# A change to a kernel

A Trainium2 kernel in raw Bass. Each change is traced through the code before it is run; then its result is given, and at the end why.

## The inputs

From the reference program:

~~~python
D_MODEL = 1024
BATCH = 1
SEQ = 1024
DEPTH = 2
DEC_BATCH = 8
DEC_SEQ = 1
PAST_LEN = 1024
PAGE_SIZE = 128
N_A_LAYERS = DEPTH // 2
N_B_LAYERS = DEPTH - N_A_LAYERS
D_RNN = D_MODEL
LRU_HEADS = 8
LRU_BLOCK = D_RNN // LRU_HEADS
LRU_CONV_W = 4
LRU_C = 8.0
N_HEADS = 16
HEAD_DIM = 64
N_KV_HEADS = 4
GROUP = N_HEADS // N_KV_HEADS
Q_WIDTH = N_HEADS * HEAD_DIM
L_CMP = 32
D_CMP = 16
CMP_HIDDEN = 128
L_SEL = 64
TOP_N = 8
WINDOW = 512
Q_BLOCK = 128
ROT_DIM = HEAD_DIM // 4
ROPE_THETA = 500000.0
N_KV_SLOTS = 4
D_FF = 3 * D_MODEL
FFN_CONV_W = 3
N_MOD = 6
EPS = 1e-6
NEG_INF = -1e30
FORCED_SCORE = 1e6
kernel_name = 'hawk_nsa_yoco_decode_step'
~~~

The reference program's inputs, by name, type and shape:

~~~text
x_prompt: float32 [1, 1024, 1024]
x_sample: float32 [8, 1, 1024]
c_prompt: float32 [1, 1024]
c_sample: float32 [8, 1024]
cache_nsa_kv: float32 [80, 128, 4, 4, 64]
page_table: int32 [8, 8]
state_nsa_win: float32 [8, 512, 2, 4, 64]
state_lru_h: float32 [1, 8, 1024]
state_lru_conv: float32 [1, 8, 3, 1024]
state_ffn_conv: float32 [2, 8, 2, 6144]
w_mod: float32 [2, 1024, 6144]
b_mod: float32 [2, 6144]
g_norm: float32 [2, 4, 1024]
w_lru_in: float32 [1, 1024, 2048]
b_lru_in: float32 [1, 2048]
w_lru_conv: float32 [1, 4, 1024]
b_lru_conv: float32 [1, 1024]
w_lru_gate: float32 [1, 2, 8, 128, 128]
b_lru_gate: float32 [1, 2, 1024]
lru_lambda: float32 [1, 1024]
w_lru_out: float32 [1, 1024, 1024]
g_kv: float32 [1024]
w_mod_kv: float32 [1024, 2048]
b_mod_kv: float32 [2048]
w_kv: float32 [1024, 1536]
pe_cmp: float32 [2, 32, 64]
w_cmp1: float32 [2, 2048, 128]
b_cmp1: float32 [2, 128]
w_cmp2: float32 [2, 128, 64]
w_nsa_qg: float32 [1, 1024, 1072]
w_nsa_out: float32 [1, 1024, 1024]
w_ffn_in: float32 [2, 1024, 6144]
w_ffn_conv: float32 [2, 3, 6144]
b_ffn_conv: float32 [2, 6144]
w_ffn_out: float32 [2, 3072, 1024]
~~~

## The kernel

This version passes the check below. Parts that the changes do not touch are left out, as marked.

~~~python
import numpy as np
import concourse.bass as bass
from concourse import mybir
F32 = mybir.dt.float32
F32R = mybir.dt.float32r
I32 = mybir.dt.int32
ALU = mybir.AluOpType
ACT = mybir.ActivationFunctionType
AXX = mybir.AxisListType.X
ds = bass.ds
P = 128
D = 1024
KT = D // P
NPR = 1024
NS = 8
TOK = NPR + NS
# ... lines 17 to 23 left out
PAIRS = 4
CHUNKS = FT // PAIRS
LRU_W = 4
EPS = 1e-6
QT = NPR // P
# ... lines 29 to 32 left out
PAGES = 8
# ... lines 34 to 44 left out
PLACE = {slot: n for n, slot in enumerate(SLOTS)}
# ... lines 46 to 57 left out
def rolled(eng, first, last, body):
    body(first)
    if last - first == 2:
        body(first + 1)
    elif last - first > 2:
        with eng.Fori(first + 1, last) as i:
            body(i)
def build(nc, a, o):
# ... lines 66 to 90 left out
    ts = sb("ts", [P, KT, NS])
# ... lines 92 to 107 left out
    def view(name, region, shape, dt=F32, at_byte=0):
        assert at_byte + 4 * int(np.prod(shape[1:])) <= REG * 5
        return sb(name, shape, dt, offset=reg[region] + at_byte)
    def pack(names, region):
        out, off = {}, 0
        for n, shape, dt in names:
            out[n] = view(n, region, shape, dt, off)
# ... lines 115 to 117 left out
    X = view("X", 4, [P, KT, TOK])
    HA = [view("hA_hi", 1, [P, KT, TOK], F32R), view("hA_lo", 2, [P, KT, TOK], F32R)]
    SS = [view("s_hi", 0, [P, KT, TOK], F32R), view("s_lo", 3, [P, KT, TOK], F32R)]
    HB = [view("hB_hi", 2, [P, KT, WIDE], F32R), view("hB_lo", 3, [P, KT, WIDE], F32R)]
    OS = [view("o_lo", 2, [P, KT, TOK], F32R), view("o_hi", 3, [P, KT, TOK], F32R)]
    XQ = view("xq", 4, [P, KT * TOK + 16])
    QR = XQ[:, 0:KT * TOK].rearrange("p (k t) -> p k t", t=TOK)
    Y = view("gelu_y", 3, [P, KT, TOK])
    O1 = view("O1", 1, [P, KT, TOK])
    O0 = view("O0", 0, [P, KT, TOK])
    G = [view("g_hi", 1, [P, PAIRS, TOK], F32R), view("g_lo", 1, [P, PAIRS, TOK], F32R, REG // 2)]
    mw = [view(f"mw{i}", 1 + i // 2, [P, 4, 1024], F32, i % 2 * 16384) for i in range(4)]
    mrow = view("mrow", 3, [P, 4, 512])
    cT = view("cT", 3, [P, KT * NC], F32, 8192)
    def norm_bufs(region):
        return pack([(f"{n}_{region}", [P, TOK], F32) for n in ("sq0", "sq1", "t0", "t1", "h0", "h1")], region)
    NB = {r: norm_bufs(r) for r in (0, 1, 2)}
    WX = [(view(f"wx_hi{r}", r, [P, 1024], F32R, 16640), view(f"wx_lo{r}", r, [P, 1024], F32R, 20736)) for r in range(2)]
    F = pack([("ua", [P, WIDE + 2], F32), ("ub", [P, WIDE + 2], F32), ("wsum", [P, 48], F32), ("bq", [P, 2], F32), ("za", [P, TOK], F32), ("zb", [P, TOK], F32),
              ("gel", [P, TOK], F32), ("g32", [P, TOK], F32), ("fst", [P, 48, 2, NS], F32),
              ("fsc", [P, 48, NS], F32), ("utail", [P, 48, 10], F32)], 4)
    L = pack([("lu", [P, TOK + 3], F32), ("uc", [P, TOK], F32), ("hs", [P, TOK], F32), ("tr", [P, TOK], F32),
              ("ti", [P, TOK], F32), ("lq", [P, TOK], F32), ("am", [P, TOK], F32), ("gw", [P, 256], F32),
              ("lst", [P, KT, 3, NS], F32), ("lh0", [P, KT, NS], F32), ("lsc", [P, KT, NS], F32),
              ("ltail", [P, KT, 11], F32), ("hlast", [P, KT, NC], F32)], 4)
    def kvbuf(name, shape, dt, off):
        return view(name, 0, shape, dt, off)
    K2 = [kvbuf("k2_k", [P, 8, 4, 64], F32, 0), kvbuf("k2_v", [P, 8, 4, 64], F32, 8192)]
    KH = [kvbuf("k_sel", [P, 2, NPR], F32, 16384), kvbuf("k_win", [P, 2, NPR], F32, 24576)]
    VT = [kvbuf("v_sel", [P, QT, 256], F32, 49152), kvbuf("v_win", [P, QT, 256], F32, 57344)]
    kb = [kvbuf(f"kb{i}", [P, WIDE], F32, 33024 + 4192 * i) for i in range(2)]
    kx = kvbuf("kx", [P, WIDE], F32, 33024 + 2 * 4192)
    perm = kvbuf("perm", [P, P], F32, 65536)
    aw = [wbase]
    def awbuf(name, shape, dt=F32):
        ap = sb(name, shape, dt, offset=aw[0])
        aw[0] += (4 * int(np.prod(shape[1:])) + 31) // 32 * 32
        assert aw[0] <= wbase + 24576
        return ap
    selm = awbuf("selm", [P, 4, QT, 16])
    gtok = awbuf("gtok", [P, QT, 48])
    gsmp = awbuf("gsmp", [NS, 48])
    wmask = awbuf("wmask", [P, 640])
    pt = [awbuf(f"pt{i}", [P, 2, 512]) for i in range(2)]
    mt2 = [view("mt2_even", 3, [P, 2, NPR]), view("mt2_odd", 3, [P, 2, NPR], F32, 8192)]
    qpk, qsw = kvbuf("qpk", [P, TOK], F32, 33024), kvbuf("qsw", [P, TOK], F32, 33024 + 4192)
# ... lines 164 to 169 stand in the diff
    C = pack([("w1k", [P, 16, P], F32), ("w1v", [P, 16, P], F32), ("w2", [P, 2, 64], F32), ("pe", [P, 64], F32),
              ("hid", [P, 2, 4, 64], F32), ("kc", [P, 2, 2, 64], F32), ("vc", [P, 2, P], F32),
              ("cadd", [P, QT, 64], F32), ("cmul", [P, QT, 64], F32), ("m1", [P, QT, 16], F32), ("m2", [P, QT, 16], F32),
              ("im0", [P, 2, 64], F32), ("im", [P, 2, 2, 4, 16], F32), ("top", [P, 8, 8], F32), ("im2", [P, 2, 4, 16], F32), ("imt", [P, 2, 2, 64], F32),
              ("cm", [P, 8], F32), ("cs", [P, 8], F32), ("ct", [P, 4, P], F32)], 3)
    C["b1c"] = misc[:, 6:8]
    OC = view("oc", 2, [P, KT, TOK])
    vall = view("vall", 0, [P, NS, PAGES, 256])
    sbuf_s = [view(f"pages{i}", 3 + i, [P, PAGES, 768]) for i in range(2)]
    skw = [view(f"kwin{i}", 3 + i, [P, 2, 512], F32, 24576) for i in range(2)]
    vwin = view("vwin", 3, [P, NS, 4, 256])
    pT = view("pT", 4, [P, 13, P])
    pnT = view("pnT", 4, [NS, 2, P], F32, 13 * 512)
    s_s = view("s_s", 4, [P, 1025], F32, 28672)
    wo_raw = view("wo_raw", 4, [P, 1024], F32, 8192)
    WO = (view("wo_hi", 4, [P, 1024], F32R, 12288), view("wo_lo", 4, [P, 1024], F32R, 16384))
    spot = [at[0]]
    at[0] = wbase + 24576
    def run_of(start, limit, items):
        off = start
        out = []
        for n, shape, dt in items:
            out.append(sb(n, shape, dt, offset=off))
            off += (4 * int(np.prod(shape[1:])) + 31) // 32 * 32
        assert off <= limit, (off, limit)
        return out
    (sw1k, sw2, sE, kcs, s_c, s_hm, s_smp, sg48, sgate, snm, ssum, sim_, stop_, sim2, ssel, pnew, ptab) = run_of(
        spots["rms"], spots["rms"] + 3 * 4128,
        [("sw1k", [P, 16, P], F32), ("sw2", [P, 2, 64], F32), ("sE", [NS, P], F32), ("kcs", [P, 2, 63], F32), ("s_c", [P, 64], F32),
         ("s_hm", [P, 16], F32), ("s_smp", [P, NS], F32), ("sg48", [P, 3, 16], F32), ("sgate", [P, 3], F32), ("snm", [P, 3], F32),
         ("ssum", [P, 3], F32), ("sim_", [P, 17], F32), ("stop_", [P, 8], F32), ("sim2", [P, 17], F32), ("ssel", [P, 17], F32),
         ("pnew", [P, 2, NS], F32), ("ptab", [1, NS * PAGES], I32)])
    aw0 = wbase
    vcs, qp0, qp1 = run_of(aw0 + 3776, aw0 + 16384, [("vcs", [P, NS, 256], F32), ("qpad0", [P, NS, 2, 32], F32),
                                                     ("qpad1", [P, NS, 2, 32], F32)])
    sw1v = sb("sw1v", [P, 16, P], offset=aw0 + 16384)
    qpad = [qp0, qp1]
    shid = sb("shid", [P, 2, 4, 64], offset=aw0)
    s_w = sb("s_w", [P, 513], offset=aw0 + 3776 + 2 * 8192)
    PA = nc.alloc_psum_tensor("PA", [P, NCH, 512], F32).ap()
    PB = nc.alloc_psum_tensor("PB", [P, NCH, 512], F32).ap()
    both = nc.alloc_psum_tensor("PCD", [P, 2, 512], F32).ap()
    PC, PD = both[:, 0, :], both[:, 1, :]
    PS = [PA, PB]
    S = {}
    def sem(n):
        if n not in S:
            S[n] = nc.alloc_semaphore(n)
        return S[n]
# ... lines 219 to 254 left out
    def add_bias(dve, d0, n, src, folded):
        t = d0 + FIRST
        dst = modT[:, t:t + n, :] if isinstance(d0, int) else modT[:, ds(t, n), :]
        bias = vec[:, t:t + n] if isinstance(d0, int) else vec[:, ds(t, n)]
        dve.wait_ge(sem("md_fold"), folded)
        dve.tensor_tensor(dst, src.rearrange("p (q c) -> p q c", c=NC), bias.unsqueeze(2).broadcast_to([P, n, NC]),
# ... lines 261 to 267 left out
    def mod_load(sp, p, tiles=mt):
        after(sp, sem("md_rows"), p)
        t = p * 2 + FIRST
        src = a["mw"][t:t + 2] if isinstance(p, int) else a["mw"][ds(t, 2)]
        sp.dma_start(tiles, src.rearrange("t p n -> p t n")).then_inc(sem("mt_in"), 16)
# ... lines 273 to 295 left out
    def square(act, n, k, src):
# ... lines 297 to 299 left out
        act.activation(c3(out) if src.ndim == 3 else out, src, ACT.Square).then_inc(sem("nsq_ready"), 1)
# ... lines 301 to 334 left out
    def ffn_act(act, l):
        E0, D0, t0 = FFN_EV[l], FFN_DONE[l], (T_FFN0, T_FFN1)[l]
        act.wait_ge(sem("x_spill"), (64, 192)[l])
        def pair(c, p, mod):
            n = c * PAIRS + (p + FT * l)
            for b, u in enumerate(("ua", "ub")):
# ... lines 341 to 365 left out
    def ffn_dve(dve, l):
# ... lines 367 to 386 left out
        def conv(c, p, n, f):
            for b, (u, z) in enumerate(((F["ua"], F["za"]), (F["ub"], F["zb"]))):
# ... lines 389 to 391 left out
                last = isinstance(c, int) and c == CHUNKS - 1 and p == PAIRS - 1 and b == 1
                if last:
# ... lines 394 to 418 left out
                if not last:
# ... lines 420 to 445 left out
        def sums_out(c, first):
            for n in range(KT):
                dve.wait_ge(sem("tile_done"), c * 16 + (D0 + 10 + n + 1 if not (first == "last") else D0 + 8 + n + 1))
                ps = PS[(D0 + n) % 2][:, :, 0:CH]
                dst = c3(O0[:, n, :])
                dve.tensor_tensor(dst, dst, ps, ALU.add).then_inc(sem("sum_out"), 1)
                if first == "last" and n >= 2:
                    acc_add(dve, (3, 7)[l], n - 1)
            if first == "last":
# ... lines 455 to 479 left out
        sums_out(CHUNKS - 1, "last")
        dve.drain()
    def ffn_pe(pe, tile, norm_tiles, l):
        t0 = (T_FFN0, T_FFN1)[l]
        E0, V0, D0 = FFN_EV[l], 48 * l, FFN_DONE[l]
        def products(ws, ps, acts, k, w0, first, last):
            whi, wlo = w_hi[ws], w_lo[ws]
            for n, (w, x) in enumerate(((whi, acts[0]), (whi, acts[1]), (wlo, acts[0]))):
                for c in range(NCH):
                    mm = pe.matmul(PS[ps][:, c, 0:CH], w[:, w0:w0 + P], x[:, k, c * CH:(c + 1) * CH],
                                   start=(first and n == 0), stop=(last and n == 2))
# ... lines 491 to 624 left out
    def kv_dve(dve):
# ... lines 626 to 637 left out
        def used(n):
            kind, t = n // 2, n % 2
            if kind < 2:
                for half in range(2):
                    for par in range(2):
                        src = kb[n % 2][half * 64:half * 64 + 64, 0:NPR].rearrange("p (n m two) -> p m n two", m=8, two=2)
                        cp = dve.tensor_copy(K2[kind][par * 64:par * 64 + 64, :, 2 * t + half, :], src[:, :, :, par])
                cp.then_inc(sem("kb_used"), 1)
# ... lines 646 to 677 left out
        dve.tensor_tensor(ts, X[:, :, NPR:TOK], msamp(7), ALU.mult)
# ... lines 679 to 690 left out
    def edge_hi(dve, shift):
        dve.tensor_copy(HB[0][:, :, NPR:TOK], ts)
# ... lines 693 to 695 left out
    def edge_lo(dve, shift):
        dve.tensor_tensor(HB[1][:, :, NPR:TOK], ts, HB[0][:, :, NPR:TOK].bitcast(F32), ALU.subtract)
# ... lines 698 to 716 left out
    def q_hi(act, first, last):
        for k in range(first, last):
# ... lines 719 to 744 left out
    def gates_pe(pe):
        pe.wait_ge(sem("gate_tanh"), 1)
        for i in range(QT):
# ... lines 748 to 763 left out
    def q_dve(dve):
# ... lines 765 to 775 left out
        dve.tensor_copy(ts, QR[:, :, NPR:TOK]).then_inc(sem("ts_kept"), 1)
# ... lines 777 to 781 left out
        dve.tensor_scalar(flat(gtok), PC[:, 0:QT * 48], 0.5, 0.5, ALU.mult, ALU.add)
        dve.tensor_scalar(gsmp, PD[0:NS, 0:48], 0.5, 0.5, ALU.mult, ALU.add).then_inc(sem("gates_ready"), 1)
        dve.drain()
    def compress_pe(pe, kv, first, last):
        out = PB[:, kv, 0:260].rearrange("p (g c) -> p g c", c=65)
        for m in range(first, last):
# ... lines 788 to 797 left out
    def stage_c_pe(pe):
# ... lines 799 to 824 left out
        def scores(u):
            t, i = u // QT, u % QT
            if u >= 2:
                pe.wait_ge(sem("sc_read"), u - 1)
            for r in range(4):
                mm = pe.matmul(blocks(PA[:, u % 2, r * P:(r + 1) * P], i), QR[:, t * 4 + r, i * P:(i + 1) * P],
# ... lines 831 to 842 left out
        for u in range(16):
            t = u // QT
# ... lines 845 to 867 left out
    def stage_c_act(act):
# ... lines 869 to 877 left out
        def exps(u):
            sc = blocks(pbuf[u % 2][:, 0:512], u % QT)
# ... lines 880 to 882 left out
        for u in range(16):
            t, i = u // QT, u % QT
# ... lines 885 to 926 left out
    def stage_c_dve(dve):
        dve.wait_ge(sem("cmp_mm"), 4)
        for half in range(2):
            hs = slice(64 * half, 64 * half + 64)
            cp = dve.tensor_copy(C["kc"][hs, :, half, 0:63], PA[hs, 0, 0:126].rearrange("p (t n) -> p t n", n=63))
        cp.then_inc(sem("cmp_ready"), 1)
# ... lines 933 to 936 left out
        def masked(u):
            i = u % QT
# ... lines 939 to 942 left out
        def highest(u):
            dve.tensor_reduce(C["cm"], blocks(PA[:, u % 2, :], u % QT), AXX, ALU.max)
        def lowered(u):
            i = u % QT
# ... lines 947 to 959 left out
        for u in range(16):
            t, i = u // QT, u % QT
# ... lines 962 to 985 left out
            if u == 0:
                dve.wait_ge(sem("cmp_mm"), 6)
                for half in range(2):
                    vs = slice(64 * half, 64 * half + 63)
                    cp = dve.tensor_copy(C["vc"][vs, :, 64 * half:64 * half + 64],
                                         PB[vs, 2, 0:128].rearrange("p (t n) -> p t n", n=64))
                cp.then_inc(sem("cmp_ready"), 1)
# ... lines 993 to 1011 left out
            if u % 4 < 2 and u >= 4:
                drop_four(dve, (u - 4) // QT, (u - 4) % QT // 4 * 4, u % 4)
# ... lines 1014 to 1024 left out
        elif step == 1:
            dve.tensor_tensor(qsw, qsw, sinT, ALU.mult)
        else:
            dve.tensor_tensor(qpk, qpk, qsw, ALU.add).then_inc(sem("q_turned"), 1)
        dve.drain()
    def pack_out(sp, t):
        sp.wait_ge(sem("q_scaled"), 4 * (t + 1))
        four = slice(4 * t, 4 * t + 4)
        for h in range(2):
            sp.dma_start(q_dram[0].rearrange("(n h d) c -> h d n c", h=2, d=16)[h][:, four],
                         QR[64 * h:64 * h + 16, four]).then_inc(sem("qpk_out"), 16)
            for half in range(2):
                to = q_dram[1].rearrange("(n h a d) c -> h a d n c", h=2, a=2, d=8)[h][1 - half][:, four]
                sp.dma_start(to, QR[64 * h + 8 * half:64 * h + 8 * half + 8, four]).then_inc(sem("qpk_out"), 16)
    def tables_in(sp):
        sp.wait_ge(sem("kb_rotated"), 4)
        for dst, src in ((cosT, a["cos_packed"]), (sinT, a["sin_packed"])):
            sp.dma_start(dst, src).then_inc(sem("qpk_in"), 16)
    def pack_in(sp, t):
        if t == 0:
            sp.wait_ge(sem("kb_used"), 12)
            sp.wait_ge(sem("kb_out0"), 16 * 6)
            sp.wait_ge(sem("kb_out1"), 16 * 6)
        else:
            sp.wait_ge(sem("qpk_turned0"), 16)
        sp.wait_ge(sem("qpk_out"), 16 * 6 * (t + 1))
        for i, dst in enumerate((qpk, qsw)):
            sp.dma_start(dst, q_dram[i][t * P:(t + 1) * P]).then_inc(sem("qpk_in"), 16)
    def turned_out(act, t):
        act.wait_ge(sem("q_turned"), t + 1)
        act.dma_start(q_dram[2][t * P:(t + 1) * P], qpk).then_inc(sem(f"qpk_turned{t}"), 16)
    def turned_back(act, t):
        act.wait_ge(sem(f"qpk_turned{t}"), 16)
        act.wait_ge(sem("sc_done"), 8 * (t + 1))
        act.wait_ge(sem("ts_kept"), 1)
# ... lines 1060 to 1066 stand in the diff
    GROUPS, LAST_GROUP, FIRST_GROUP, UNIT_END, SLOT, EVICTED = [], [], [], [], [], []
    _pos, _owner = 0, [None] * RING
    for _j, (_r, _t, _i) in enumerate(BLOCKS):
        _tiles = []
        for _b in range(2):
            _kt = branch_tiles(_i, _b)
            if _pos + len(_kt) > RING:
                _pos = 0
            SLOT.append(_pos)
            _tiles += [(_b, _k, _pos + _n) for _n, _k in enumerate(_kt)]
            _pos += len(_kt)
            UNIT_END.append(None)
        FIRST_GROUP.append(len(GROUPS))
        for _p in range(0, len(_tiles), 4):
            _g = _tiles[_p:_p + 4]
            EVICTED.append(max([_owner[_x] + 1 for _, _, _x in _g if _owner[_x] is not None], default=0))
            for _b, _k, _x in _g:
                _owner[_x] = len(GROUPS)
                UNIT_END[2 * _j + _b] = len(GROUPS)
            GROUPS.append((_j, _g))
        LAST_GROUP.append(len(GROUPS) - 1)
    NG = len(GROUPS)
    NU = 2 * len(BLOCKS)
    def runs(g, split_diagonal):
        j, tiles = GROUPS[g]
        i = BLOCKS[j][2]
        out = []
        for n, (b, k, x) in enumerate(tiles):
            if out and out[-1][0] == b and not (split_diagonal and b == 0 and k == i):
                out[-1][4] += 1
            else:
                out.append([b, k, x, n, 1])
        return out
    def att_pe(pe):
        pe.wait_ge(sem("sc_read"), 16)
        pe.wait_ge(sem("ct_ready"), 16)
        pe.wait_ge(sem("oc_done"), 16)
        pe.wait_ge(sem("md_add"), 18)
# ... lines 1105 to 1111 stand in the diff
                for half in range(2):
                    hs = slice(64 * half, 64 * half + 64)
                    mm = pe.matmul(PS[half][:, g % 2, n * P:(n + w) * P], QR[hs, r + 4 * t, i * P:(i + 1) * P],
                                   KH[b][hs, t, k * P:(k + w) * P], start=True, stop=True, skip_group_check=True)
            mm.then_inc(sem("s_done"), 1)
        def transposes(g):
            j, tiles = GROUPS[g]
            pe.wait_ge(sem("p_ready"), 2 * (2 * j + tiles[-1][0]) + 2)
            after(pe, sem("pt_ready"), g)
            for half in range(2):
                for n, (b, k, x) in enumerate(tiles):
                    for e in range(2):
                        q = slice(64 * e, 64 * e + 64)
                        c = (half * len(tiles) + n) * 64
                        mm = pe.transpose(PCD[e][:, c:c + 64], ring[half][q, x * P:(x + 1) * P], ident[q, q])
            mm.then_inc(sem("t_done"), 1)
        def values(g):
            j, tiles = GROUPS[g]
            r, t, i = BLOCKS[j]
            if g == FIRST_GROUP[j]:
                after(pe, sem("oc_added"), j - 1)
            pe.wait_ge(sem("pt_ready"), g + 1)
            for n, (b, k, x) in enumerate(tiles):
                for half in range(2):
                    mm = pe.matmul(PS[j % 2][64 * half:64 * half + 64, 2, 0:P],
                                   VT[b][:, k, t * P + 64 * half:t * P + 64 * half + 64],
                                   flat(pt[g % 2])[:, (half * len(tiles) + n) * P:(half * len(tiles) + n + 1) * P], start=(b == 0 and k == 0),
                                   stop=(b == 1 and k == i), skip_group_check=True)
            mm.then_inc(sem("pv_done"), 1)
        for s in range(NG + LAG + 1):
            if 0 <= s - LAG < NG:
                transposes(s - LAG)
            if s < NG:
                scores(s)
            if 0 <= s - LAG - 1:
# ... lines 1147 to 1151 left out
    def att_act(act):
# ... lines 1153 to 1157 left out
        def exps(u):
            n = len(branch_tiles(BLOCKS[u // 2][2], u % 2)) * P
            for half in range(2):
                act.wait_ge(sem("max_done"), 2 * UNIT_END[u] + half + 1)
                p = ring[half][:, SLOT[u] * P:SLOT[u] * P + n]
                act.activation(p, p, ACT.Exp, bias=nmx[:, u % 16, half:half + 1], scale=-1.0,
                               accum_out=psm[:, u % 16, half:half + 1]).then_inc(sem("exp_done"), 1)
        for s in range(NG + LAG):
            if 0 <= s - LAG:
                copy_out(s - LAG)
            for u in range(NU):
                if UNIT_END[u] == s - 1:
                    exps(u)
        act.drain()
    def att_dve(dve):
        def maxima(g):
            j, tiles = GROUPS[g]
            r, t, i = BLOCKS[j]
            dve.wait_ge(sem("s_done"), g + 1)
            for half in range(2):
                if half == 0:
                    after(dve, sem("t_done"), EVICTED[g])
                    dve.memset(dmark, 0.0)
                for b, k, x, n, w in runs(g, True):
                    ps, pb = PS[half][:, g % 2, n * P:(n + w) * P], ring[half][:, x * P:(x + w) * P]
                    nm = nmx[:, (2 * j + b) % 16, half:half + 1]
                    first = 3e38 if k == branch_tiles(i, b)[0] else nm
                    if b == 0 and k < i:
                        v3 = lambda ap: ap.rearrange("p (j k) -> p j k", k=64)
                        m = selm[:, 2 * t + half, i, 2 * k:2 * (k + w)].unsqueeze(2).broadcast_to([P, 2 * w, 64])
                        mx = dve.tensor_tensor_reduce(v3(pb), v3(ps), m, -SCALE, first, ALU.add, ALU.min, nm)
                    else:
                        c0 = 640 - (i + 1 - k) * P
                        mx = dve.tensor_tensor_reduce(pb, ps, wmask[:, c0:c0 + w * P], -SCALE, first, ALU.add, ALU.min, nm)
                    dve.drain()
                mx.then_inc(sem("max_done"), 1)
        def add(j):
            r, t, i = BLOCKS[j]
# ... lines 1196 to 1201 stand in the diff
                    dve.wait_ge(sem("exp_done"), 2 * (u + 1))
                    dve.reciprocal(psm[:, u % 16, :], psm[:, u % 16, :]).then_inc(sem("sum_inverted"), 1)
            if s == 10:
                rank_four(dve, 1, 4)
            if s in (12, 14):
                drop_four(dve, 1, 4, (s - 12) // 2)
            if s - LAG - 2 in LAST_GROUP:
                add(LAST_GROUP.index(s - LAG - 2))
            if s < NG:
                maxima(s)
        dve.drain()
    def stage_c_pool(pool):
        for u in range(16):
            t, i = u // QT, u % QT
            pb = pbuf[u % 2]
            pool.wait_ge(sem("pc_done"), u + 1)
            if u >= 2:
                pool.wait_ge(sem("ctr_done"), u - 1)
            if i < 2:
                pool.memset(pb[:, 512:1024], 0.0)
                pool.drain()
            pool.tensor_tensor(blocks(pb[:, 512:1024], i), blocks(pb[:, 0:512], i),
                               gtok[:, i, t * 8:t * 8 + 8].unsqueeze(2).broadcast_to([P, 8, seen(i)]), ALU.mult).then_inc(sem("pg_ready"), 1)
    def att_pool(pool):
        for u in range(NU):
            r, t, i = BLOCKS[u // 2]
            b = u % 2
            n = len(branch_tiles(i, b)) * P
            pool.wait_ge(sem("sum_inverted"), u + 1)
            pool.tensor_tensor(pmark, zero[0:1], zero[0:1], ALU.add)
            for half in range(2):
                gate = 16 + (2 * b + t) * 8 + 2 * r + half
                p = ring[half][:, SLOT[u] * P:SLOT[u] * P + n]
                pool.tensor_scalar(p, p, gtok[:, i, gate:gate + 1], psm[:, u % 16, half:half + 1],
                                   ALU.mult, ALU.mult).then_inc(sem("p_ready"), 1)
# ... lines 1237 to 1239 left out
    FILL = (PAGES + 1) * 16
    def new_rows(pe, s, b, out, rhs_of):
        q = s // 2
        for t in range(2):
            mm = pe.matmul(out, qpad[b][:, s, t, :], rhs_of(t), start=(s % 2 == 0 and t == 0), stop=(s % 2 == 1 and t == 1),
# ... lines 1245 to 1248 left out
    def smp_pe(pe):
        pe.wait_ge(sem("oc_added"), 64)
        pe.wait_ge(sem("smp_in"), 16 * 7)
        def rows(bank, c0, n, s):
            q = 32 * (s // 2)
            return bank[q:q + 32, c0:c0 + n]
# ... lines 1255 to 1260 left out
        for s in range(NS + 1):
            if s < NS:
                big = sbuf_s[s % 2]
                pe.wait_ge(sem(f"page_in{s % 2}"), FILL * (s // 2 + 1))
# ... lines 1265 to 1267 left out
                for kv in range(2):
                    for m in range(16):
                        rhs = big[:, :, kv * 256 + (m % 8) * 32:kv * 256 + (m % 8) * 32 + 32].rearrange("p j (g b) -> p j g b", b=8)
                        dst = out[kv][:, :, 1:65] if m < 8 else out[kv][:, :, 0:64]
                        mm = pe.matmul(dst.rearrange("p g (j b) -> p j g b", b=8), (sw1k if kv == 0 else sw1v)[:, m, :],
# ... lines 1273 to 1287 left out
            if s < NS:
                for t in range(2):
                    keys = [(PB[:, 0, :], s // 2, skw[s % 2][:, t, :])]
                    keys += [(PA[:, c, :], turned(s // 2, c), big[:, 4 * c:4 * c + 4, 512 + t * P:512 + (t + 1) * P]) for c in range(2)]
                    for bank, q, rhs in keys:
                        mm = pe.matmul(bank[32 * q:32 * q + 32, :], qpad[1][:, s, t, :], rhs, start=(s % 2 == 0 and t == 0),
# ... lines 1294 to 1327 left out
        pe.wait_ge(sem("vall_in"), 16 * NS * PAGES)
        pe.wait_ge(sem("pT_half"), 1)
        pe.wait_ge(sem("pT_ready"), 1)
        for k in range(PAGES):
            value_rows(k, lambda cs: pT[:, k, cs], lambda s: vall[:, s, k, :], False, False)
        value_rows(0, lambda cs: pnT[:, 0, cs], lambda s: v_new[0:NS, 0, :], False, True).then_inc(sem("so_mm"), 1)
    def out_first(pe):
        whi, wlo = WO
        def terms(k, c):
            for n, (w, x) in enumerate(((whi, OS[1]), (whi, OS[0]), (wlo, OS[1]))):
# ... lines 1338 to 1355 left out
    def smp_act(act):
        def keys_out(q):
            act.wait_ge(sem("page_used"), 2 * q + 2)
            for c in range(2):
                p = 32 * turned(q, c)
                act.activation(s_s[32 * q:32 * q + 32, c * 512:(c + 1) * 512], PA[p:p + 32, c, :], ACT.Copy).then_inc(sem("keys_out"), 1)
        for s in range(NS):
            act.wait_ge(sem("shid_done"), s + 1)
            if s:
                act.wait_ge(sem("skc_done"), s)
            for kv in range(2):
                gl = act.activation(shid[:, kv, :, 0:63], hidden(PB[:, 1 + kv, :]), ACT.Gelu_apprx_tanh,
                                    bias=C["b1c"][:, kv:kv + 1])
            gl.then_inc(sem("shid_ready"), 1)
            if s >= 2 and s % 2 == 0:
                keys_out(s // 2 - 1)
        keys_out(NS // 2 - 1)
        for n, (buf, w) in enumerate(((s_c, 63), (s_w, 513), (s_s, 1025))):
            if n == 2:
                act.wait_ge(sem("sT_done"), 1)
                act.activation(pT[:, 8:12, :].rearrange("p k n -> p (k n)"), PC, ACT.Copy)
                act.activation(pnT[:, 1, :], PB[0:NS, 1, P:2 * P], ACT.Copy).then_inc(sem("pT_early"), 1)
                act.wait_ge(sem("sT_done"), 2)
                act.activation(pT[0:64, 12, :], PD[0:64, 0:P], ACT.Copy).then_inc(sem("pT_early"), 1)
            act.wait_ge(sem("sneg_ready"), n + 1)
            act.activation(buf[:, 0:w], buf[:, 0:w], ACT.Exp, bias=snm[:, n:n + 1], scale=SCALE if n < 2 else -1.0,
                           accum_out=ssum[:, n:n + 1]).then_inc(sem("sexp_done"), 1)
        act.wait_ge(sem("sT_done"), 3)
        act.activation(pT[:, 0:4, :].rearrange("p k n -> p (k n)"), PA[:, 0, :], ACT.Copy).then_inc(sem("pT_half"), 1)
        act.wait_ge(sem("vwin_used"), 1)
        for k in range(KT):
            act.activation(OS[1][:, k, 0:NPR], OC[:, k, 0:NPR], ACT.Copy).then_inc(sem("o_hi"), 1)
        act.wait_ge(sem("so_copied"), 1)
        act.activation(OS[1][:, :, NPR:TOK], OC[:, :, NPR:TOK], ACT.Copy).then_inc(sem("o_hi"), 1)
    def smp_dve(dve):
# ... lines 1391 to 1404 stand in the diff
            dve.tensor_copy(kcs, PC[:, 0:126].rearrange("p (t n) -> p t n", n=63))
            dve.tensor_copy(vcs[0:63, s, :], PD[0:63, 0:256]).then_inc(sem("skc_ready"), 1)
        dve.drain()
        def shifted(n, buf, w):
            dve.drain()
            dve.tensor_reduce(snm[:, n:n + 1], buf[:, 0:w], AXX, ALU.max)
            dve.drain()
            dve.tensor_scalar(snm[:, n:n + 1], snm[:, n:n + 1], -SCALE, None, ALU.mult).then_inc(sem("sneg_ready"), 1)
        def normalised(n, buf, w, gate):
            dve.wait_ge(sem("sexp_done"), n + 1)
            dve.reciprocal(ssum[:, n:n + 1], ssum[:, n:n + 1])
            dve.drain()
            return dve.tensor_scalar(buf[:, 0:w], buf[:, 0:w], ssum[:, n:n + 1], gate, ALU.mult, ALU.mult)
        dve.wait_ge(sem("ss_done"), 1)
        dve.memset(s_c[:, 63:64], 0.0)
        dve.tensor_copy(s_c[:, 0:63], PA[:, 2, 64:127])
        shifted(0, s_c, 63)
        dve.tensor_copy(s_w[:, 1:512], PB[:, 0, 1:512])
        dve.memset(s_w[:, 0:1], NEG)
        dve.tensor_copy(s_w[:, 512:513], PA[:, 2, 1:2])
        shifted(1, s_w, 513)
        dve.wait_ge(sem("sgate_mm"), 1)
        for b in range(3):
            dve.tensor_tensor(sg48[:, b, :], PD[:, 256 + b * 16:272 + b * 16], s_hm, ALU.mult)
        dve.drain()
        dve.tensor_reduce(sgate, sg48, AXX, ALU.add)
        dve.drain()
        dve.tensor_scalar(s_s[:, 1024:1025], PA[:, 2, 0:1], -SCALE, None, ALU.mult)
        dve.tensor_scalar(snm[:, 2:3], PA[:, 2, 0:1], -SCALE, None, ALU.mult)
        normalised(0, s_c, 63, 1.0).then_inc(sem("pc_ready"), 1)
        normalised(1, s_w, 513, sgate[:, 2:3])
        dve.drain()
        dve.tensor_scalar(pnew[:, 1, :], s_smp, s_w[:, 512:513], None, ALU.mult).then_inc(sem("sp_ready"), 1)
        dve.wait_ge(sem("simp_mm"), 1)
        dve.tensor_scalar(s_c[:, 0:63], s_c[:, 0:63], sgate[:, 0:1], None, ALU.mult).then_inc(sem("sp_ready"), 1)
# ... lines 1440 to 1462 left out
        dve.drain()
        dve.memset(dmark, 0.0).then_inc(sem("pT_ready"), 1)
        def low(k, cols):
            src = OC[:, :, cols] if k is None else OC[:, k, cols]
            hi = OS[1][:, :, cols] if k is None else OS[1][:, k, cols]
            dst = OS[0][:, :, cols] if k is None else OS[0][:, k, cols]
            dve.tensor_tensor(dst, src, hi.bitcast(F32), ALU.subtract).then_inc(sem("o_ready"), 1)
        for k in range(5):
            dve.wait_ge(sem("o_hi"), k + 1)
            low(k, slice(0, NPR))
        dve.wait_ge(sem("so_mm"), 1)
        dve.tensor_copy(s_w[:, 0:512].rearrange("p (a n) -> p a n", n=256), PB[:, 0:3:2, 0:256]).then_inc(sem("so_rows"), 1)
        for k in range(5, KT):
            dve.wait_ge(sem("o_hi"), k + 1)
            low(k, slice(0, NPR))
        dve.wait_ge(sem("so_done"), 1)
        rows4 = PC.rearrange("p (a t s x) -> p a t s x", a=2, t=2, s=2)
        for t in range(2):
            for half in range(2):
                hs = slice(64 * half, 64 * half + 64)
                for par in range(2):
                    x0 = 48 * par + 8 * t + 4 * half
                    dst = OC[hs, 4 * t:4 * t + 4, NPR + par:TOK:2].rearrange("p r (a s) -> p a s r", a=2)
                    cp = dve.tensor_copy(dst, rows4[hs, :, t, :, x0:x0 + 4])
        cp.then_inc(sem("so_copied"), 1)
        dve.wait_ge(sem("o_hi"), KT + 1)
        dve.drain()
        low(None, slice(NPR, TOK))
        dve.drain()
    def smp_sp(sp):
        sp.wait_ge(sem("sel_ready"), 4)
        sp.wait_ge(sem("oc_done"), 16)
        for t in range(2):
            sp.wait_ge(sem(f"q_back{t}"), 32)
        sp.dma_start(ptab, a["page_table"]).then_inc(sem("ptab_in"), 16)
# ... lines 1498 to 1505 stand in the diff
            if s == 1:
                sp.wait_ge(sem("oc_added"), 64)
# ... lines 1508 to 1517 stand in the diff
            sp.dma_start(vwin[:, s, :, :].rearrange("p k n -> p (k n)"), a["vwin"][s]).then_inc(sem("vwin_in"), 16)
    @block.sync
    def _(sp):
        for dst, src in ((cT, a["cT"]), (vec, a["vec"]), (fold, a["fold"]), (ident, a["ident"])):
            sp.dma_start(dst, src).then_inc(sem("const_in"), 16)
        for q in range(4):
            sp.dma_start(X[:, 2 * q:2 * q + 2, :].rearrange("p k t -> p (k t)"),
                         a["xT"][:, 2 * q * TOK:(2 * q + 2) * TOK]).then_inc(sem(f"x_in{q}"), 16)
        for b in range(4):
            sp.dma_start(mw[b], a["mw"][4 * b:4 * b + 4].rearrange("t p n -> p t n")).then_inc(sem(f"mw_in{b}"), 16)
        def tile_load(t, b):
            after(sp, sem("w_split"), t - 1)
            src = a["w"][t] if isinstance(t, int) else a["w"][ds(t, 1)].rearrange("o p n -> (o p) n")
            sp.dma_start(w_raw[b], src).then_inc(sem(f"w_in{b}"), 16)
        def stream(t0, t1):
            n = (t1 - t0) // 2
            if n:
                rolled(sp, 0, n, lambda i: [tile_load(i * 2 + t0 + c, (t0 + c) % 2) for c in range(2)])
            if (t1 - t0) % 2:
                tile_load(t1 - 1, (t1 - 1) % 2)
        tile_load(0, 0)
        tile_load(1, 1)
        mod_load(sp, 0)
        sp.wait_ge(sem("t_ready"), 8)
        sp.wait_ge(sem("h_ready"), 8)
        sp.dma_start(L["lst"].rearrange("p a b c -> p (a b c)"), a["lst"]).then_inc(sem("st_in"), 16)
        sp.dma_start(L["lh0"].rearrange("p a b -> p (a b)"), a["lh0"]).then_inc(sem("st_in"), 16)
        def gate_weights(j):
            after(sp, sem("gate_mm"), j * 3)
            src = a["gw"][j] if isinstance(j, int) else a["gw"][ds(j, 1)].rearrange("o p n -> (o p) n")
            sp.dma_start(L["gw"], src).then_inc(sem("gw_in"), 16)
        gate_weights(0)
        tile_load(2, 0)
        tile_load(3, 1)
        with sp.Fori(1, KT) as j:
# ... lines 1553 to 1604 left out
        for dst, src in ((cosT, a["cos"]), (sinT, a["sin"])):
            sp.dma_start(dst, src).then_inc(sem("rope_in"), 16)
# ... lines 1607 to 1622 left out
        for dst, n in ((C["cadd"], "cadd"), (C["cmul"], "cmul"), (C["m1"], "m1"), (C["m2"], "m2"), (wmask, "wmask")):
            sp.dma_start(flat(dst), a[n]).then_inc(sem("att_in"), 16)
# ... lines 1625 to 1648 left out
    def _(pool):
# ... lines 1650 to 1666 left out
        def ffn_splits(t0, d0):
# ... lines 1668 to 1671 left out
            for i, d in enumerate((-1, 0, 2, 4)):
# ... lines 1673 to 1693 left out
    def _(act):
# ... lines 1695 to 1697 left out
        act.activation(sp2, ts[:, :, 0], ACT.Exp).then_inc(sem("exp_lam"), 1)
        def squares(n, src, ready):
            b = NB[NREG[n]]
            for k in range(KT):
# ... lines 1702 to 1705 left out
                act.activation(b[f"sq{k % 2}_{NREG[n]}"], src[:, k, :], ACT.Square).then_inc(sem("sq_ready"), 1)
# ... lines 1707 to 1715 left out
        def modulate(n, dst, scale, shift):
            b = NB[NREG[n]]
            for k in range(KT):
                act.wait_ge(sem("t_ready"), k + 1)
                t, h = b[f"t{k % 2}_{NREG[n]}"], b[f"h{k % 2}_{NREG[n]}"]
                act.activation(dst[0][:, k, 0:NPR], t[:, 0:NPR], ACT.Identity, bias=mcol(shift, k), scale=mcol(scale, k))
# ... lines 1722 to 1840 left out
    def _(pe):
# ... lines 1842 to 1848 left out
        def tile(t, ws, ps, acts, K=KT, kw=P, off=0, h0=None, between=None, hs="h_ready", width=CH, freed=None):
            whi, wlo = (w_hi[ws], w_lo[ws]) if isinstance(ws, int) else ws
            for k in range(K):
                if h0 is not None:
                    pe.wait_ge(sem(hs), h0 + k + 1)
                w0 = k * kw + off
                for n, (w, x) in enumerate(((whi, acts[0]), (whi, acts[1]), (wlo, acts[0]))):
# ... lines 1856 to 1880 left out
        def norm_tiles(t, p0, hn, evicted, n):
# ... lines 1882 to 1886 left out
            def terms(b, k, pairs, first, last):
                for i, (w, x) in enumerate(pairs):
                    for c in range(NCH):
                        mm = pe.matmul(PS[(p0 + b) % 2][:, c, 0:CW], w[(t + b) % 2][:, k * P:(k + 1) * P],
                                       x[:, k, c * CW:(c + 1) * CW], start=(first and i == 0), stop=last)
# ... lines 1892 to 1923 left out
        def first_tiles(t, p0, hn, evicted, between):
            def terms(b, k, pairs, thirds, first, last):
                for n, (w, x) in enumerate(pairs):
                    for c in thirds:
                        mm = pe.matmul(PS[(p0 + b) % 2][:, c, 0:CW], w[(t + b) % 2][:, k * P:(k + 1) * P],
                                       x[:, k, c * CW:(c + 1) * CW], start=(first and n == 0), stop=last)
# ... lines 1930 to 1968 left out
        def lru_pair(j):
            for b in range(2):
# ... lines 1971 to 1974 left out
                first = isinstance(j, int) and j == 0
                tile(None, b, b, HA, h0=0 if first and b == 0 else None,
                     between=None if first or b else lambda c: gate_chunk(j - 1, c))
# ... lines 1978 to 1982 left out
        def out_terms(n, k, thirds=range(NCH)):
            for i, (w, x) in enumerate(((w_hi[n], SS[0]), (w_hi[n], SS[1]), (w_lo[n], SS[0]))):
# ... lines 1985 to 2049 left out
    def _(dve):
# ... lines 2051 to 2059 left out
        dve.tensor_scalar(ts[:, :, 1], lam, -1.0, 0.0, ALU.mult, ALU.max)
        dve.scalar_tensor_tensor(ts[:, :, 0], lam, -1.0, lam, ALU.mult, ALU.min).then_inc(sem("lru_prep"), 1)
        dve.wait_ge(sem("exp_lam"), 1)
        y, y2, acc = ts[:, :, 2], ts[:, :, 3], ts[:, :, 4]
# ... lines 2064 to 2080 left out
        dve.scalar_tensor_tensor(sp2, ts[:, :, 1], 2.0, acc, ALU.mult, ALU.add)
# ... lines 2082 to 2089 left out
        def normed_samples(src, r=rms[:, NPR:TOK]):
            dve.tensor_tensor(ts, src[:, :, NPR:TOK], r.unsqueeze(1).broadcast_to([P, KT, NS]), ALU.mult)
            dve.drain()
        def modulate(n, src, dst, scale, shift):
# ... lines 2094 to 2100 left out
            normed_samples(src)
            dve.tensor_tensor(ts, ts, msamp(scale), ALU.mult)
            dve.drain()
            dve.tensor_tensor(ts, ts, msamp(shift), ALU.add)
            dve.drain()
            dve.tensor_copy(dst[0][:, :, NPR:TOK], ts)
            dve.drain()
            dve.tensor_tensor(dst[1][:, :, NPR:TOK], ts, dst[0][:, :, NPR:TOK].bitcast(F32), ALU.subtract)
            for k in range(KT + 1):
                if k < KT:
                    if k >= 2:
                        dve.wait_ge(sem("hi_done"), k - 1)
                    dve.tensor_tensor(b[f"t{k % 2}_{NREG[n]}"][:, 0:NPR], src[:, k, 0:NPR], rms[:, 0:NPR],
                                      ALU.mult).then_inc(sem("t_ready"), 1)
                if k >= 1:
                    dve.wait_ge(sem("hi_done"), k)
                    dve.tensor_tensor(dst[1][:, k - 1, 0:NPR], b[f"h{(k - 1) % 2}_{NREG[n]}"][:, 0:NPR],
                                      dst[0][:, k - 1, 0:NPR].bitcast(F32), ALU.subtract).then_inc(sem("h_ready"), 1)
            dve.drain()
        def residual(r, n, src, gate, scale=None, shift=None):
# ... lines 2121 to 2129 left out
            normed_samples(src, PB[:, 2, P - NS:P])
            dve.tensor_tensor(ts, ts, msamp(gate), ALU.mult)
            dve.drain()
            dve.tensor_tensor(X[:, :, NPR:TOK], X[:, :, NPR:TOK], ts, ALU.add)
            if n < 7:
                dve.wait_ge(sem("row_out"), n + 1)
            def weighted(k):
                dve.tensor_tensor(b[f"t{k % 2}_{NREG[n]}"][:, 0:NPR], src[:, k, 0:NPR], rows, ALU.mult)
# ... lines 2138 to 2143 left out
            if scale is not None:
                dve.tensor_tensor(ts, X[:, :, NPR:TOK], msamp(scale), ALU.mult)
# ... lines 2146 to 2154 left out
            if scale is not None:
                dve.tensor_tensor(HB[1][:, :, NPR:TOK], ts, HB[0][:, :, NPR:TOK].bitcast(F32), ALU.subtract)
# ... lines 2157 to 2159 left out
                dve.tensor_tensor(ts, X[:, :, NPR:TOK], X[:, :, NPR:TOK], ALU.mult)
                dve.drain()
                dve.tensor_reduce(rms[:, NPR:TOK], ts.rearrange("p k s -> p s k"), AXX, ALU.add).then_inc(sem("edge_lo"), 1)
# ... lines 2163 to 2168 left out
        for k in (1, 2):
            dve.tensor_tensor(ts, L["lst"][:, :, k, :], vb("w_lru_conv", 8 * k, KT, NS), ALU.mult)
            dve.drain()
            dve.tensor_tensor(tmp, tmp, ts, ALU.add)
# ... lines 2173 to 2199 left out
        def lru_state(j):
            q, am, hs = L["lq"], L["am"], L["hs"]
            dve.wait_ge(sem("root_ready"), j + 1)
            dve.tensor_tensor(q, q, rms, ALU.mult).then_inc(sem("root_used"), 1)
            dve.tensor_tensor(ts[:, 0, :], am[:, NPR:TOK], kslice(L["lh0"], j), ALU.mult)
            dve.drain()
            dve.tensor_tensor_scan(hs[:, 0:NPR], am[:, 0:NPR], q[:, 0:NPR], 0.0, ALU.mult, ALU.add)
            dve.tensor_tensor(hs[:, NPR:TOK], q[:, NPR:TOK], ts[:, 0, :], ALU.add).then_inc(sem("lq_used"), 1)
            dve.drain()
            dve.tensor_copy(kslice(L["hlast"], j), hs[:, NPR - 1:TOK])
            dve.drain()
            dve.tensor_tensor(hs, hs, kslice(Y, j), ALU.mult)
            dve.drain()
            dve.tensor_copy(kslice(SS[0], j), hs)
            dve.drain()
            dve.tensor_tensor(kslice(SS[1], j), hs, kslice(SS[0], j).bitcast(F32), ALU.subtract).then_inc(sem("s_ready"), 1)
            dve.drain()
        def lru_tail():
            j = KT - 1
            tr, ti, q, am, uc, hs = (L[n] for n in ("tr", "ti", "lq", "am", "uc", "hs"))
# ... lines 2220 to 2231 left out
            for c in range(NCH):
# ... lines 2233 to 2236 left out
                if c == NCH - 1:
                    dve.tensor_tensor(ts[:, 0, :], am[:, NPR:TOK], kslice(L["lh0"], j), ALU.mult)
                dve.drain()
                dve.tensor_tensor_scan(hs[:, ps], am[:, ps], q[:, ps], hs[:, c * CH - 1:c * CH] if c else 0.0, ALU.mult, ALU.add)
                if c == NCH - 1:
                    dve.tensor_tensor(hs[:, NPR:TOK], q[:, NPR:TOK], ts[:, 0, :], ALU.add)
                    dve.drain()
                    dve.tensor_copy(kslice(L["hlast"], j), hs[:, NPR - 1:TOK])
                dve.drain()
                y = kslice(Y, j)
                dve.tensor_tensor(y[:, cs], hs[:, cs], y[:, cs], ALU.mult)
# ... lines 2248 to 2315 left out
def _constants():
# ... lines 2317 to 2332 left out
    q = np.arange(P)[:, None, None] + P * np.arange(QT)[None, :, None]
# ... lines 2334 to 2353 left out
def _layout(I):
# ... lines 2355 to 2395 left out
    a["pages"] = np.concatenate(by_block + [c[:, :, 2].reshape(NPHYS, P, 2, 2, 64).transpose(0, 3, 4, 2, 1).reshape(NPHYS, P, 256)], 2)
    a["pages_v"] = c[:, :, 3].reshape(NPHYS, P, 256)
# ... lines 2398 to 2400 left out
    a["page_table"] = A("page_table").reshape(1, NS * PAGES)
# ... lines 2402 to 2438 left out
~~~

## The check

Each version is built for the chip and then run in the instruction-level simulator with its race detector on. The run must end, and the outputs must be finite and agree with the reference within bounds. A version can fail by a data race, a semaphore race, a deadlock, NaN or inf, wrong values, a read of memory that it has not written, or a refusal by the build. The simulator fills memory that was never written with NaN and refuses most reads of bytes that still belong to an earlier tile. The race detector takes semaphore waits and drains, with what follows from them, as order. Queue order serves between TensorE's matmuls and transposes, except in the row-tile case below; on another engine it does not order a compute instruction's write after an earlier compute instruction's read, whatever the distance. It also counts as data races, when nothing orders them, two engines on one PSUM bank and 32-partition quadrant, reads included; two matmuls from different row tiles of one tiling mode into one bank and quadrant; and two Pool instructions in which different Q7 cores both read or both write the same 16 partitions, the cores being counted from each operand's start partition. A wait on an engine's compute instruction covers its earlier compute instructions. Most reads of SBUF or PSUM bytes last written under another tensor's name are refused, padding included.

## Change 1, to the kernel above

~~~diff
--- before.py
+++ after.py
@@ -164,6 +164,7 @@
     mr2 = kvbuf("mr2", [P, 2, P], F32, 41376)
     csil2, fold2 = kvbuf("csil2", [P, 96], F32, 46016), kvbuf("fold2", [P, NC], F32, 46400)
     nmx, psm = awbuf("nmx", [P, 16, 2]), awbuf("psm", [P, 16, 2])
+    q_keep = awbuf("q_keep", [P, 4, NS])
     RING = 32
     ring = [kvbuf(f"ring{h}", [P, RING * P], F32, 32768 * h) for h in range(2)]
     pbuf = [kvbuf(f"pbuf{i}", [P, NPR], F32, 4096 * i) for i in range(2)]
@@ -1060,7 +1061,8 @@
         for h in range(2):
             act.dma_start(QR[64 * h:64 * h + 16, 4 * t:4 * t + 4, :],
                           q_dram[2][t * P:(t + 1) * P].rearrange("(n h d) c -> h d n c", h=2, d=16)[h]).then_inc(sem(f"q_back{t}"), 16)
-    BLOCKS = [(r, t, i) for r in range(4) for t in range(2) for i in range(QT)]
+    BLOCKS = [(r, t, i) for t in range(2) for r in range(4) for i in range(QT)]
+    HALF = len(BLOCKS) // 2
     LAG = 5
     def branch_tiles(i, b):
         return list(range(0 if b == 0 else max(0, i - 4), i + 1))
@@ -1105,7 +1107,7 @@
         pe.wait_ge(sem("qpk_turned1"), 16)
         def scores(g):
             r, t, i = BLOCKS[GROUPS[g][0]]
-            if g == FIRST_GROUP[QT * t]:
+            if g == FIRST_GROUP[HALF * t]:
                 pe.wait_ge(sem(f"q_back{t}"), 32)
             after(pe, sem("max_done"), 2 * (g - 1))
             for b, k, x, n, w in runs(g, False):
@@ -1196,6 +1198,8 @@
             dve.wait_ge(sem("pv_done"), LAST_GROUP[j] + 1)
             dst = OC[:, r + 4 * t, i * P:(i + 1) * P]
             dve.tensor_tensor(dst, dst, PS[j % 2][:, 2, 0:P], ALU.add).then_inc(sem("oc_added"), 1)
+        dve.wait_ge(sem("q_back0"), 32)
+        dve.tensor_copy(q_keep, QR[:, 0:4, NPR:TOK]).then_inc(sem("q_kept"), 1)
         for s in range(NG + LAG + 2):
             for u in range(NU):
                 if UNIT_END[u] == s - 2:
@@ -1391,14 +1395,15 @@
         for b in range(2):
             dve.memset(flat(qpad[b]), 0.0)
         dve.drain()
-        for b, src in enumerate((ts, QR[:, :, NPR:TOK])):
+        for b in range(2):
             for par in range(2):
                 for t in range(2):
                     for half in range(2):
                         hs = slice(64 * half, 64 * half + 64)
                         c0 = 16 * par + 8 * t + 4 * half
-                        cp = dve.tensor_copy(qpad[b][hs, par:NS:2, t, c0:c0 + 4],
-                                             src[hs, 4 * t:4 * t + 4, par:NS:2].rearrange("p r s -> p s r"))
+                        rows4 = ts[hs, 4 * t:4 * t + 4, par:NS:2] if b == 0 else \
+                            QR[hs, 4:8, NPR + par:TOK:2] if t else q_keep[hs, :, par:NS:2]
+                        cp = dve.tensor_copy(qpad[b][hs, par:NS:2, t, c0:c0 + 4], rows4.rearrange("p r s -> p s r"))
             cp.then_inc(sem("qpad_ready"), 1)
         for s in range(NS):
             dve.wait_ge(sem("skc_done"), s + 1)
@@ -1498,8 +1503,8 @@
         for dst, n in ((sw1k, "w1k"), (sw1v, "w1v"), (sw2, "w2"), (perm, "rowsum"), (sE, "rows"), (s_hm, "head_of_row"), (s_smp, "sample_of_row")):
             sp.dma_start(flat(dst), a[n]).then_inc(sem("smp_in"), 16)
         sp.wait_ge(sem("ptab_in"), 16)
-        def pages(s, src, dst, name):
-            for j in range(PAGES):
+        def pages(s, src, dst, name, first=0, last=PAGES):
+            for j in range(first, last):
                 page = sp.value_load(ptab[0:1, s * PAGES + j:s * PAGES + j + 1], min_val=0, max_val=NPHYS - 1)
                 sp.dma_start(dst(j), a[src][ds(page, 1)].rearrange("o p n -> (o p) n")).then_inc(sem(name), 16)
         for s in range(NS):
@@ -1508,10 +1513,16 @@
                 sp.wait_ge(sem("qpad_ready"), 2)
             if s >= 2:
                 sp.wait_ge(sem("page_used"), s - 1)
-            pages(s, "pages", lambda j: sbuf_s[s % 2][:, j, :], f"page_in{s % 2}")
+            pages(s, "pages", lambda j: sbuf_s[s % 2][:, j, :], f"page_in{s % 2}", 5 if s == 1 else 0)
             sp.dma_start(flat(skw[s % 2]), a["kwin"][s]).then_inc(sem(f"page_in{s % 2}"), 16)
+            if s == 0:
+                sp.wait_ge(sem("s_done"), LAST_GROUP[HALF - 1] + 1)
+                sp.wait_ge(sem("q_kept"), 1)
+                pages(1, "pages", lambda j: sbuf_s[1][:, j, :], "page_in1", 0, 5)
+                for early in (2, 3):
+                    pages(early, "pages_v", lambda j: vall[:, early, j, :], "vall_in", 0, 4)
             if s >= 1:
-                pages(s - 1, "pages_v", lambda j: vall[:, s - 1, j, :], "vall_in")
+                pages(s - 1, "pages_v", lambda j: vall[:, s - 1, j, :], "vall_in", 4 if s - 1 in (2, 3) else 0)
         pages(NS - 1, "pages_v", lambda j: vall[:, NS - 1, j, :], "vall_in")
         sp.wait_ge(sem("page_used"), NS - 1)
         for s in range(NS):
~~~

### Trace

1. Hunks in order.
 - `q_keep = awbuf(...)`: a new [P,4,8] F32 buffer (128 bytes) after `psm` in the `aw` area.
 - `BLOCKS` now runs t outermost; `HALF` = 32.
 - `scores`: the wait on `q_back{t}` moves to `FIRST_GROUP[HALF * t]`.
 - `att_dve`: a wait on `q_back0`, then a copy of `QR[:, 0:4, NPR:TOK]` into `q_keep`, incrementing `q_kept`.
 - `smp_dve`: `qpad[1]` is filled from `q_keep` for t = 0 and from `QR` for t = 1.
 - `smp_sp`, `pages`: gets `first`/`last`.
 - `smp_sp`, loop: five pages of sample 1 and four value pages of samples 2 and 3 are loaded early; the later calls are shortened.

2. Place of `q_keep`. The `awbuf` calls are printed without a gap from `selm` on, the rest standing in the diff context.
 - `selm`: 4*8*16*4 = 2048, ending at 2048.
 - `gtok`: 8*48*4 = 1536, ending at 3584.
 - `gsmp`: 192, ending at 3776, which agrees with the 3776 where `vcs` starts.
 - `wmask`: 2560, ending at 6336.
 - `pt0` and `pt1`: 4096 each, ending at 14528.
 - `nmx` and `psm`: 128 each, ending at 14784.
 - `q_keep`: 14784 to 14912. The assertion limit is 24576, so there is space.

3. Does another name own those bytes while `q_keep` is live? `run_of(aw0 + 3776, aw0 + 16384, ...)` with `aw0 = wbase` lays `vcs` (8*256*4 = 8192) at 3776 to 11968, `qpad0` (8*2*32*4 = 2048) at 11968 to 14016, and `qpad1` at 14016 to 16064. So `q_keep` lies wholly inside `qpad1`, at its byte 768: with 256 bytes per sample that is s = 3, t = 0, all 32 columns. In the old kernel, of the `awbuf` buffers, only `nmx`, `psm` and `pt` lay there, and those are attention buffers.

4. Block order. Block 0 is (r 0, t 0, i 0), block 31 is (3, 0, 7), block 32 is (0, 1, 0), block 63 is (3, 1, 7). `FIRST_GROUP[0]` and `FIRST_GROUP[32]` are thus the first groups of each t, and the waits on `q_back0` and `q_back1` stand there. The accumulator bank stays `j % 2`, and `add(j)` takes r, t, i from `BLOCKS`, so addresses follow. The t = 1 selection steps at s = 10, 12 and 14 now come long before block 32, which is later than before in the group order. Nothing goes wrong here.

5. The new copy in `att_dve`. The `q_back0` semaphore receives two DMAs of 16, and 32 is the full count, which the Trainium skill's DMA page requires before the data counts as landed. Those DMAs write only partitions 0:16 and 64:80; the rest of `QR` was already read on this engine by `dve.tensor_copy(ts, QR[:, :, NPR:TOK])`, and `turned_back` waits on `ts_kept`. Can the wait deadlock? The PE's first score already needs `q_back0`, and the maxima need that score, so the wait demands nothing new. Source and destination are SBUF on VectorE, a legal copy.

6. Early page loads. `sbuf_s[1]` starts region 4; five pages take 5*768*4 = 15360 bytes. `QR` tiles 0 to 3 take 4*1032*4 = 16512, so only t = 0 bytes are hit. Their last attention reader is the group `LAST_GROUP[HALF - 1]`, covered by `sp.wait_ge(sem("s_done"), LAST_GROUP[HALF - 1] + 1)`; the sample copy is covered by `q_kept`. The t = 1 scores read bytes from 16512 on.

7. Early value pages. `vall` has 8192 bytes per sample. Sample 2, pages 0 to 3: 16384 to 20480, which is `k_sel[:, 0, :]`. Sample 3: 24576 to 28672, which is `k_win[:, 0, :]`. Both are t = 0 halves, read only by t = 0 scores, closed by the same `s_done` wait; `ring0` ends at 16384 and is untouched.

8. Counts. `page_in1` for sample 1 gets five early pages, three later and one `kwin` load: 9*16 = 144 = `FILL`. `vall_in` gets 4 + 4 pages for samples 2 and 3 and eight elsewhere, 64 pages in all, matching `16 * NS * PAGES`. The totals hold.

9. Now `smp_dve` against step 3. In order: `for b in range(2): dve.memset(flat(qpad[b]), 0.0)`, then `dve.drain()`, then the copies. Is `q_keep` read before the memset? Its only reader is the new `rows4` expression, after the drain. The b = 1 memset writes zeros to 14016 through 16064, including all of 14784 to 14912, under the name `qpad1`.

10. First trips of the copies. With b = 0 all eight read `ts`, and they write `qpad0`, below 14016. With b = 1, par 0, t 0, half 0 the source is `q_keep[0:64, :, 0:8:2]`. Those bytes were last written by the memset as `qpad1`. The simulator refuses this VectorE copy's read of bytes last written under another tensor's name. No rewrite under `q_keep` stands between: `att_dve` wrote it once, before its loop. The refusal is met on this instruction on every schedule, since the VectorE order of write, memset, drain and read is fixed in the code.

11. Consequences behind it. If the read were allowed, the t = 0 query columns of `qpad[1]` would be zeros (the copies even write into s = 3, t = 0 of `qpad1`), giving wrong sample scores. At par = 1, the write of `qpad1[hs, 1::2, 0, 16:20]` also lands on `q_keep` bytes the par = 0 copy read, with no drain printed between: a write after a read on VectorE that queue order does not serve. Both come after step 10's read.

12. Weighing. The reorder, the early DMAs and the counts hold up. The certain fault is the aliasing of `q_keep` with `qpad1`: the saved queries are cleared before use and then read under a name whose bytes belong to `qpad1`. The overlap itself passes the build, since `qpad1` already overlaid `awbuf` storage there. The forecast is a refused read of another tile's bytes, ahead of the possible race and of wrong values.

Verdict before the run: it reads memory that it has not written, or goes out of bounds (chance of passing: 3 in 100).

### Result

The version read memory that it had not written, or went out of bounds.

~~~text
RuntimeError: Attempt to read data for sbuf tensor q_keep_165 (id: 122) accessed memory that's potentially conflicting with
  - qpad1_221 (line 73, 
~~~

## Trying a fix

Steps 3, 9 and 10 found this fault: `q_keep`, at bytes 14784 to 14912 above `wbase`, lies inside `qpad1`, whose `memset` precedes the read. The message names exactly `q_keep` and `qpad1`; it is cut after "line 73". The repair needs bytes outside both queries' padded buffers; 16064 to 16384 is free.

~~~diff
--- before.py
+++ after.py
@@ -165,5 +165,5 @@
     csil2, fold2 = kvbuf("csil2", [P, 96], F32, 46016), kvbuf("fold2", [P, NC], F32, 46400)
     nmx, psm = awbuf("nmx", [P, 16, 2]), awbuf("psm", [P, 16, 2])
-    q_keep = awbuf("q_keep", [P, 4, NS])
+    q_keep = sb("q_keep", [P, 4, NS], offset=wbase + 16064)
     RING = 32
     ring = [kvbuf(f"ring{h}", [P, RING * P], F32, 32768 * h) for h in range(2)]
~~~

`qpad1` ends at 16064 and `sw1v` starts at 16384, so the 128 bytes at 16064 to 16192 survive the memsets and the copies, and the possible write after read of step 11 goes too. The attention buffers end at 14784. The risk is a left-out user of that gap, or a race of the early page loads that the refusal hid; steps 6 to 8 found their bytes and counts sound, so a pass is likely. Chance of passing: 85 in 100.

The patched version passed the check.

The pass confirms that `q_keep` at 16064 to 16192, between the end of `qpad1` and `sw1v`, is written and read as the simulator allows; it was not run on a chip. That is a cure: the saved queries outlive both memsets, and no wait or load of the change is given up. The try's "16064 to 16384 is free" holds for the printed layouts only. The offset is fixed by hand, so a longer `run_of` list would need it moved.

## Why change 1 failed

The deciding rule is the check's: most reads of bytes last written under another tensor's name are refused, and this copy's read is one of them. Before the change, `qpad[1]` took all its queries from `QR`, which does not overlap `qpad1`, so clearing `qpad1` first cost nothing.

A chip would be harmed too (not run): by the code, the memset destroys the saved queries, so the t = 0 columns of `qpad[1]` come out wrong.

The trace in hindsight. Steps 2 and 3 decided it by adding the `awbuf` sizes and setting them against `run_of`; steps 9 and 10 followed the memset to the read. Steps 3, 9 and 10 hold on a recount, and so do the 144 for `page_in1`, the 64 value pages, and 15360 against 16512.

Step 10's fixed order rests in part on the left-out lines that likely call `att_dve` before `smp_dve`. The result settles that the overlap builds and that the read is refused. Step 11's second fault, the write of `qpad1` columns 16:20 over bytes just read, is real in the failing layout but was not reached; the patched version lacks it, since `q_keep` no longer overlaps `qpad1`. The reorder, early loads and counts of steps 4 to 8 stand unchanged in the patched version, which passed with them as a whole.

To carry over. When a change adds a buffer to save data from one phase for a later one, add up its byte range and compare it with every buffer that is laid over the same area and used up to the last read of the saved data, looking for a memset or write before that read.
